# A change to a kernel

A Trainium2 kernel in Tile. Each change is traced through the code before it is run; then its result is given, and at the end why.

## The inputs

From the reference program:

~~~python
D_MODEL = 1024
BATCH = 1
SEQ = 512
DEPTH = 1
GRID_W = 64
CTX_LEN = 256
D_MIX = D_MODEL
GLA_WIDTH = D_MIX // 2
POOL_WIDTH = D_MIX - GLA_WIDTH
GLA_HEADS = 4
GLA_DV = GLA_WIDTH // GLA_HEADS
GLA_DK = GLA_DV // 2
GLA_QK = GLA_HEADS * GLA_DK
GATE_RANK = 16
GATE_NORMALIZER = 16.0
GLA_CHUNK = 64
POOL_GROUPS = 4
POOL_GC = POOL_WIDTH // POOL_GROUPS
POOL_WINDOWS = (2, 4, 8, 16)
N_EXPERTS = 32
TOP_K = 4
D_FF = D_MODEL
SWIGLU_LIMIT = 7.0
SWIGLU_ALPHA = 1.702
EXPERT_BLOCK = 128
N_MOD = 6
EPS = 1e-6
D_IN = 2 * GLA_QK + 2 * GLA_WIDTH + 2 * GATE_RANK + POOL_WIDTH
SPLIT_POINTS = (GLA_QK, 2 * GLA_QK, 2 * GLA_QK + GLA_WIDTH, 2 * GLA_QK + 2 * GLA_WIDTH,
                2 * GLA_QK + 2 * GLA_WIDTH + GATE_RANK, 2 * GLA_QK + 2 * GLA_WIDTH + 2 * GATE_RANK)
CHUNK = 64
D_MIX_2 = D_MODEL
N_GROUPS = 4
GW = D_MIX_2 // N_GROUPS
HEAD_DIM = 64
N_HEADS_GROUP = GW // HEAD_DIM
ATTN_LEFT_CHUNKS = 8
N_BAND = ATTN_LEFT_CHUNKS + 1
REL_CLIP = 256
NEG_INF = -1e30
def setup_inputs(seed=0):
    out = dict(first_inputs(seed))
    for name, value in second_inputs(seed + 1).items():
        if name != "x":
            out[name + "_2"] = value
    return out
def setup_inputs(seed=0):
    import zlib
    import numpy as np
    out = dict(_drawn_inputs(seed))
    spreads = {}
    factors = {'norm_mix_w': 3.553,
     'gla_norm_w': 6.421,
     'b_router': 20.713,
     'b_gu': 33.716,
     'b_down': 39.03,
     'attn_rel_bias_2': 2.909,
     'rwkv_w2_2': 4.448,
     'rwkv_a0_2': 2.799,
     'rwkv_ln_b_2': 5.35,
     'lru_ba_2': 64.0,
     'lru_bx_2': 41.637,
     'norm_mlp_w': 8.0}
    for name, (base, spread) in spreads.items():
        noise = np.random.default_rng([zlib.crc32(name.encode()), seed]).standard_normal(out[name].shape)
        drawn = base * np.exp(spread * noise) if base else spread * noise
        out[name] = __import__('jax').numpy.asarray(drawn.astype(out[name].dtype))
    for name, factor in factors.items():
        out[name] = (out[name] * factor).astype(out[name].dtype)
    return out
~~~

## The kernel

This version passes the check below. Parts that the changes do not touch are left out, as marked.

~~~python
from collections import deque
from contextlib import ExitStack
import numpy as np
import concourse.bass as bass
import concourse.tile as tile
from concourse import mybir
from concourse._compat import with_exitstack
F32 = mybir.dt.float32
F32R = mybir.dt.float32r
F16 = mybir.dt.float16
BF16 = mybir.dt.bfloat16
I32 = mybir.dt.int32
# ... lines 13 to 16 left out
PSUM = bass.MemoryType.PSUM
DRAM = bass.MemoryType.DRAM
P = 128
T = 512
D = 1024
KD = D // P
NT = T // P
TC = 256
NTC = TC // P
TA = T + TC
NE = 32
FF = 1024
# ... lines 29 to 34 stand in the diff
WIN2_ORDER = (2560, 2048, 1792, 2304, 768, 1536, 1024, 1280, 0, 256, 512, 2688, 2944)
SMALLS = [
    ("cvec", 16), ("b_ada", 48), ("norm_mix_w", 8), ("b_gk", 4), ("gla_norm_w", 1), ("pool_scale", 4),
    ("lb_logits", 2), ("hgrn_norm", 2), ("mu", 7), ("w0", 2), ("a0", 2),
    ("k_k", 2), ("k_a", 2), ("r_k", 2), ("ln_w", 2), ("ln_b", 2), ("conv_w", 8), ("conv_b", 2), ("ba", 2),
# ... lines 40 to 56 left out
CONSTS2 = [(f"lv{l}", 64) for l in LEVELS] + [("m_lt", 64), ("m_le", 64), ("blk", 128)]
# ... lines 58 to 63 left out
def shape_consts2():
# ... lines 65 to 71 left out
    c["blk"] = np.arange(128)[:, None] // 64 == np.arange(128)[None, :] // 64
    return np.ascontiguousarray(np.concatenate([np.asarray(c[n], np.float32) for n, _ in CONSTS2], axis=1))
# ... lines 74 to 81 left out
    same = (s // 64) == (t // 64)
# ... lines 83 to 94 left out
def pool_consts():
    rows, cols = T // 64, 64
    out = np.zeros((4, T, T), np.float32)
    def one(n, w):
        pos = np.arange(n)
        lo = w // 2
# ... lines 101 to 107 left out
        mc, cc = one(cols, w)
# ... lines 109 to 111 left out
def smalls_layout(i):
    def cm(v):
# ... lines 114 to 138 left out
class Ring:
    def __init__(self, nc):
        self.nc = nc
        self.free, self.live, self.limit = deque(), deque(), {}
        self.plan, self.tiles, self.issued = [], {}, 0
    def extend(self, pool, n, prefix=None):
        self.limit[id(pool)] = prefix
        for _ in range(n):
# ... lines 147 to 149 left out
    def fill(self):
        while self.issued < len(self.plan) and self.free:
            pool = self.free.popleft()
            key, shape, src = self.plan[self.issued]
# ... lines 154 to 156 left out
            t = pool.tile(shape, F32, tag="ring", name=f"w_{self.issued}")
# ... lines 158 to 161 left out
    def get(self, key):
        self.fill()
        return self.tiles[key]
    def done(self, n=1):
        for _ in range(n):
# ... lines 167 to 170 left out
def tile_blocks(ctx, tc, A, out, taps=None, stop=None):
    nc = tc.nc
    V, S, G, PE = nc.vector, nc.scalar, nc.gpsimd, nc.tensor
    uid = [0]
    def tl(pool, shape, dt=F32, tag=None, bufs=None):
        uid[0] += 1
        kw = {}
        if bufs is not None:
            kw["bufs"] = bufs
        return pool.tile(shape, dt, tag=tag, name=f"{tag}_{uid[0]}", **kw)
# ... lines 181 to 183 left out
    def mm(o, l, r, start, stop):
        PE.matmul(o, l, r, start=start, stop=stop, skip_group_check=True)
    def rsqrt(pool, y, x, scale, eps, n):
        m = tl(pool, [P, n], F32, "rsq_m", 2)
        V.tensor_scalar(m, x, scale, eps, op0=ALU.mult, op1=ALU.add)
        h = tl(pool, [P, n], I32, "rsq_h", 2)
        V.tensor_scalar(h, m.bitcast(I32), 1, None, op0=ALU.arith_shift_right)
# ... lines 191 to 199 left out
    ringp = ctx.enter_context(tc.tile_pool(name="ringp", bufs=NRING, side="right"))
# ... lines 201 to 212 left out
    def SM(n, j=None):
        a, b = SOFF[n]
        return sm[:, a:b] if j is None else sm[:, a + j:a + j + 1]
    ring = Ring(nc)
    ring.extend(ringp, NRING)
    crp = ctx.enter_context(ExitStack())
    prp = crp.enter_context(tc.tile_pool(name="prp", bufs=NFIRST, side="right", reuse_waits="tile"))
# ... lines 220 to 267 left out
    def split(pool, src, tag, bufs, shape=None):
        shape = list(shape or src.shape)
        hi = tl(pool, shape, F32R, tag + "h", bufs)
        lo = tl(pool, shape, F32R, tag + "l", bufs)
        S.copy(hi, src)
        V.tensor_tensor(lo, src, hi.bitcast(F32), op=ALU.subtract)
        return hi, lo
# ... lines 275 to 277 left out
    with ExitStack() as c1:
        ps = c1.enter_context(tc.tile_pool(name="ps1", bufs=8, space=PSUM))
        def bank(shape=None, bufs=None):
            return tl(ps, shape or [P, 512], F32, "bank")
        def ada_rest(pool, rows, half):
# ... lines 283 to 296 left out
            for q in range(4):
                pq = bank()
                mm(pq, ones, acc[:, q * 512:(q + 1) * 512], True, True)
                hs = slice((q % 2) * 512, (q % 2) * 512 + 512)
# ... lines 301 to 306 left out
        with ExitStack() as c2:
            with ExitStack() as c3:
                px = c3.enter_context(tc.tile_pool(name="px", bufs=1, side="right", reuse_waits="tile"))
# ... lines 310 to 320 left out
                for i in range(6):
                    junk = tl(pn, [P, D], BF16, "junk", 2)
                    src = xt[:, i, :] if i < NT else ct[:, i - NT, :]
# ... lines 324 to 341 left out
                for i in range(6):
                    src = xt[:, i, :] if i < NT else ct[:, i - NT, :]
# ... lines 344 to 358 left out
                pg = c2.enter_context(tc.tile_pool(name="pg", bufs=1, reuse_waits="tile"))
# ... lines 360 to 370 left out
                def wblk(a, w):
                    hi = tl(px, [P, KD, 256], F32R, "wbh", 2)
                    lo = tl(px, [P, KD, 256], F32R, "wbl", 2)
                    src = ring.get(("win", a))
# ... lines 375 to 399 left out
                hi, lo = wblk(256, 256)
                for b in range(2):
                    cm_gemm(hi, lo, b * P, XC, lambda acc, t0, n, b=b: S.copy(qk[f"k{b}"][:, t0:t0 + n], acc[:, :n]))
                for half in range(2):
                    hi, lo = wblk(512 + 256 * half, 256)
                    tm_gemm(hi, lo, [4, 5, 0, 1, 2, 3],
                            lambda acc, i, half=half: S.copy(vt[:, i, half * 256:half * 256 + 256], acc[:, :256]))
                hi, lo = wblk(0, 256)
# ... lines 408 to 410 left out
                hi, lo = wblk(1536, 128)
                cm_gemm(hi, lo, 0, XC, lambda acc, t0, n: S.copy(r_sb[:, t0:t0 + n], acc[0:32, :n]))
                for half in range(2):
                    hi, lo = wblk(1568 + 256 * half, 256)
                    tm_gemm(hi, lo, range(NT),
                            lambda acc, i, half=half: S.copy(plt[:, i, half * 256:half * 256 + 256], acc[:, :256]))
                for half in range(2):
                    hi, lo = wblk(1024 + 256 * half, 256)
# ... lines 419 to 429 left out
            pmix = c1.enter_context(tc.tile_pool(name="pmix", bufs=1, side="right", reuse_waits="tile"))
            mix = tl(pmix, [P, KD, T], F32, "mix")
            with tc.tile_pool(name="ppool", bufs=1, reuse_waits="tile") as pq_:
# ... lines 433 to 445 left out
            pl = c2.enter_context(tc.tile_pool(name="pl", bufs=1, reuse_waits="tile"))
# ... lines 447 to 451 left out
            for j in range(4):
                e = tl(pl, [P, TA], F32, f"cum{j}", 1)
                m = tl(pl, [P, TA], F32, "gm", 4)
                for (t0, n) in ((0, T), (T, TC)):
                    pz = bank()
# ... lines 457 to 472 left out
            at = [tl(pl, [P, NT, P], F32, f"at{dr}", 1) for dr in range(2)]
# ... lines 474 to 476 left out
            for pr in range(2):
                for j in (pr, 2 + pr):
# ... lines 479 to 487 left out
                    qi = tl(pl, [P, T], F32, "qi", 3)
                    dm = tl(pl, [P, T], F32, "gt2", 2)
                    kl = tl(pl, [P, TA], F32, "gm", 4)
# ... lines 491 to 502 left out
                    klt = tl(pl, [P, 6, P], F32, "klt", 2)
# ... lines 504 to 536 left out
                for hh in range(2):
                    h = 2 * pr + hh
                    rw = slice(hh * 64, hh * 64 + 64)
# ... lines 540 to 547 left out
                    po = bank()
                    first = True
                    for i in range(NT):
# ... lines 551 to 553 left out
                        first = False
# ... lines 555 to 560 left out
                    sq = tl(pl, [P, T], F32, "gt2", 2)
# ... lines 562 to 569 left out
        prow = c1.enter_context(tc.tile_pool(name="prow", bufs=1, side="right", reuse_waits="tile"))
# ... lines 571 to 574 left out
        with tc.tile_pool(name="pada", bufs=1, reuse_waits="tile") as pada:
# ... lines 576 to 580 left out
        prt = cr.enter_context(tc.tile_pool(name="prt", bufs=1, reuse_waits="tile"))
# ... lines 582 to 596 left out
        with tc.tile_pool(name="pwo", bufs=1, reuse_waits="tile") as pw:
# ... lines 598 to 629 left out
            for i in range(NT):
# ... lines 631 to 659 left out
                nm = tl(pw, [P, 1], F32, "nm", 2)
# ... lines 661 to 694 left out
            cmx = tl(pw, [P, 4], F32, "cmx")
# ... lines 696 to 703 left out
    with ExitStack() as c1:
        prg = c1.enter_context(tc.tile_pool(name="prg", bufs=NMOE, side="right", reuse_waits="tile"))
        ring.extend(prg, NMOE, ("gu", "dn"))
        pe = c1.enter_context(tc.tile_pool(name="pe", bufs=1, reuse_waits="tile"))
        ps = c1.enter_context(tc.tile_pool(name="ps2", bufs=1, space=PSUM, reuse_waits="tile"))
# ... lines 709 to 712 left out
        for n in range(3):
            braw = tl(pe, [P, FF], F32, "yout", 2)[0:NE]
            src = A["b_gu"][:, n * FF:(n + 1) * FF] if n < 2 else A["b_down"]
# ... lines 716 to 724 left out
        def tr_bank(shape=None):
# ... lines 726 to 817 left out
    with tc.If(nr > 0):
        with tc.tile_pool(name="pov", bufs=1) as pv, tc.tile_pool(name="psv", bufs=1, space=PSUM) as pz:
            pmc = tl(pv, [P, NE, NT], F16, "pmc")
            V.tensor_copy(pmc, pm16)
            with tc.For_i(0, nr, 1):
                V.tensor_scalar(pmc, pmc, -float(P), None, op0=ALU.add)
                with tc.For_i(0, NE, 1) as ev:
# ... lines 825 to 850 left out
                    def turned(src, tag):
                        t = tl(pv, [P, KD, P], F32, tag)
                        for hf in range(2):
# ... lines 854 to 857 left out
                            S.copy(t[:, hf * 4:hf * 4 + 4, :], p4.rearrange("p (k c) -> p k c", c=P))
                        return t
                    xT = turned(xg, "xT")
                    pgu = tl(pz, [P, 2 * FF], F32, "pgu")
# ... lines 862 to 878 left out
                    pdn = tl(pz, [P, D], F32, "pdn")
# ... lines 880 to 891 left out
    if True:
        if stop == "moe":
            for nm, t_ in (("y", y_dram),):
                if taps and nm in taps:
                    nc.sync.dma_start(taps[nm], t_)
            return
    x2_dram = tl(dram, [T, D], F32, "x2_dram")
    cgo = ctx.enter_context(ExitStack())
# ... lines 900 to 905 stand in the diff
    hl_ = tl(phT, [P, KD, T], F32R, "h2l")
    def transposed(pool, bank, src, dst_h, dst_l, i):
        ts = slice(i * P, (i + 1) * P)
        for hf in range(2):
            pt = bank()
            for k in range(4):
                PE.transpose(pt[:, k * P:(k + 1) * P], src[:, (hf * 4 + k) * P:(hf * 4 + k + 1) * P], ident)
            p3 = pt.rearrange("p (k c) -> p k c", c=P)
            ks = slice(hf * 4, hf * 4 + 4)
            S.copy(dst_h[:, ks, ts], p3)
            V.tensor_tensor(dst_l[:, ks, ts], p3, dst_h[:, ks, ts].bitcast(F32), op=ALU.subtract)
    with tc.tile_pool(name="pf", bufs=1, reuse_waits="tile") as pf, \
            tc.tile_pool(name="psf", bufs=1, space=PSUM, reuse_waits="tile") as psf:
# ... lines 919 to 922 left out
        for i in range(NT):
# ... lines 924 to 946 left out
            transposed(pf, lambda: tl(psf, [P, 512], F32, "tr", 4), t, hh_, hl_, i)
    tap("h2h", hh_.bitcast(F32))
    tap("h2l", hl_.bitcast(F32))
# ... lines 950 to 952 left out
    ck = ctx.enter_context(ExitStack())
    pk = ck.enter_context(tc.tile_pool(name="pk", bufs=1, reuse_waits="tile"))
# ... lines 955 to 959 left out
    def C2(n):
        return cs2[:, COFF2[n][0]:COFF2[n][1]]
# ... lines 962 to 964 left out
        return ap.rearrange("p (n c) -> p n c", c=P)
    def hs(hh):
        return slice(hh * 64, hh * 64 + 64)
# ... lines 968 to 980 stand in the diff
    pwb = cwb.enter_context(tc.tile_pool(name="pwb", bufs=1, side="right", reuse_waits="tile"))
    prx = ctx.enter_context(ExitStack())
    pr = prx.enter_context(tc.tile_pool(name="prw", bufs=1, reuse_waits="tile"))
    def gemms():
        blocks = []
        for a in WIN2_ORDER:
            w = 128 if a == 2560 else 256
            for b in range(w // P):
# ... lines 989 to 1008 stand in the diff
            yield
    def received(cb, acc):
        if 14 <= cb < 21:
            j = cb - 14
# ... lines 1013 to 1022 stand in the diff
            G.memset(x[:, 0:3], 0.0)
            S.copy(x[:, 3:T + 3], acc)
            gin[cb] = x
        else:
# ... lines 1027 to 1029 left out
            else:
                S.copy(t, acc)
            gin[cb] = t
    KAPPA = float(np.exp(-0.5))
# ... lines 1034 to 1042 stand in the diff
        bs = slice(b * P, (b + 1) * P)
        if b == 0:
            lora = tl(pw, [P, 256], F32, "lora")
            nc.scalar.dma_start(lora, A["lora"])
            gin["lora"] = lora
            S.activation(lo[0:32], lo[0:32], AF.Tanh)
            S.activation(lo[64:128], lo[64:128], AF.Sigmoid)
        lora = gin["lora"]
        sg, av = wide("sg"), wide("av")
        pz = bk()
        mm(pz, lora[0:32, bs], lo[0:32, :], True, True)
        S.activation(sg, pz, AF.Sigmoid, bias=SM("w0", b))
# ... lines 1055 to 1064 stand in the diff
        cs3 = c64(cs)
        V.tensor_tensor(phi[:, 0:7], cs3[:, 0:7, 63], cs3[:, 0:7, 31], op=ALU.subtract)
        V.tensor_tensor(phi[:, 0:7], phi[:, 0:7], cs3[:, 1:8, 31], op=ALU.add)
        S.activation(phi[:, 0:7], phi[:, 0:7], AF.Exp, scale=-KAPPA)
        ep = wide("ep")
        V.tensor_tensor(c64(ep), cs3, cs3[:, :, 31:32].broadcast_to([P, 8, 64]), op=ALU.subtract)
        V.tensor_tensor(sg, ep, sg, op=ALU.subtract)
        S.activation(sg, sg, AF.Exp, scale=-KAPPA)
        S.activation(cs, ep, AF.Exp, scale=KAPPA)
        S.activation(ep, ep, AF.Exp, scale=-KAPPA)
# ... lines 1075 to 1081 stand in the diff
        for i in range(NT):
            mm(pz[:, i], sq[:, i * P:(i + 1) * P], C2("blk")[:, 0:P:64], True, True)
        n8, r8 = tl(pw, [P, 8], F32, "n8", 2), tl(pw, [P, 8], F32, "r8", 2)
        V.tensor_scalar(n8, pz.rearrange("p n h -> p (n h)"), 1e-24, None, op0=ALU.max)
        rsqrt(pw, r8, n8, 1.0, 0.0, 8)
        yield
        V.tensor_scalar(sq, av, -1.0, SM("k_a", b), op0=ALU.add, op1=ALU.mult)
        k2 = k_
        V.scalar_tensor_tensor(k2, sq, 1.0, k_, op0=ALU.add, op1=ALU.mult)
        kt = wide("kt")
        V.tensor_tensor(kt, k2, cs, op=ALU.mult)
# ... lines 1093 to 1100 stand in the diff
                mm(pz[hs(hh), i * P:(i + 1) * P], r8[:, 2 * i + hh:2 * i + hh + 1].broadcast_to([P, 64]), ident, True, True)
        V.tensor_tensor(kk, kk, pz, op=ALU.mult)
        ar = tl(pw, [P, NT, 2, P], F32, "ar", 1)
# ... lines 1104 to 1110 stand in the diff
        lk = tl(pw, [P, 2, NT, 2, 64], F32, "lk", 1)
        m2 = cs2[:, COFF2["m_lt"][0]:COFF2["m_le"][1]].rearrange("p (z c) -> p z c", z=2)
        for src, dst in ((bt, lb), (kt, lk)):
            pl4 = [bk([P, NT, 2, 64]) for _ in range(2)]
            for i in range(NT):
                for cc in range(2):
                    for hh in range(2):
                        mm(pl4[hh][hs(cc), i], src[hs(hh), i * P + cc * 64:i * P + cc * 64 + 64],
                           ar[hs(hh), i, :, hs(cc)], True, True)
# ... lines 1120 to 1123 left out
        ktm, vtm = (tl(pw, [P, NT, P], F32, n, 1) for n in ("ktm", "vtm"))
        while 18 + b not in gin:
            yield
        v_ = gin[18 + b]
        for n, src in enumerate((None, bt, kt, v_)):
            pt = bk()
            for i in range(NT):
                PE.transpose(pt[:, i * P:(i + 1) * P], ar[:, i, 0, :] if n == 0 else src[:, i * P:(i + 1) * P], ident)
            if n == 2:
                S.copy(ktm, t128(pt))
            elif n == 3:
                S.copy(vtm, t128(pt))
            else:
                pv = pt.rearrange("p (n h c) -> p h n c", h=2, c=64)
                for hh in range(2):
# ... lines 1139 to 1153 stand in the diff
                for cc in range(2):
                    mm(o[hs(cc), n], l[hs(cc), n], r[hs(cc), n], True, True)
        def nxt(l):
            nl = sq8("tA")
            V.tensor_tensor(nl, nab, lvl(l), op=ALU.mult)
            return nl
        xt_ = sq8("kt")
        V.tensor_tensor(xt_, nab, lvl(1), op=ALU.mult)
        V.tensor_tensor(xt_, xt_, C("id64").unsqueeze(1).broadcast_to([P, 8, 64]), op=ALU.add)
        nl = nxt(2)
        pt = bk([P, 8, 64])
        for n in range(8):
            for cc in range(2):
                mm(pt[hs(cc), n], xt_[hs(cc), n], C("id64")[hs(cc)], True, True)
        x_ = sq8("bt")
        S.copy(x_, pt)
        yield
        for l in (2, 4, 8, 16, 32):
            pu = bk([P, 8, 64])
            each(pu, nl, x_)
            us = sq8("tA")
            S.copy(us, pu)
# ... lines 1176 to 1178 left out
            py = bk([P, 8, 64])
            each(py, us, xt_)
            if l < 32:
                px_ = bk([P, 8, 64])
# ... lines 1183 to 1186 left out
        every = [(hh, i, cc) for i in range(NT) for hh in range(2) for cc in range(2)]
        pg_ = bk([P, 2, NT, 64])
        for hh, i, cc in every:
            mm(pg_[hs(cc), hh, i], lk[hs(cc), hh, i, 0], vtm[hs(cc), i, hs(hh)], True, True)
        S.copy(rr[:, :, :, 64:128], pg_)
        yield
        xv = xt_.rearrange("p (h n) c -> p h n c", h=2)
        pw2 = [bk([P, NT, P]) for _ in range(2)]
        for hh, i, cc in every:
            mm(pw2[hh][hs(cc), i], xv[hs(cc), hh, i], rr[hs(cc), hh, i], True, True)
        wu = tl(pw, [P, 2, NT, P], F32, "wu", 1)
        for hh in range(2):
            S.copy(wu[:, hh], pw2[hh])
        yield
# ... lines 1201 to 1223 stand in the diff
        py0 = bk([P, 2, NT, 64])
# ... lines 1225 to 1231 stand in the diff
            pc_ = bk([P, 64])
            for hh in range(2):
                mm(pc_[hs(hh)], gt[hs(hh), c // 2, c % 2], ms[hs(hh), c // 2, c % 2], True, True)
            V.scalar_tensor_tensor(ms[:, (c + 1) // 2, (c + 1) % 2], pc_, phi[:, c:c + 1], hp[:, c // 2, c % 2],
                                   op0=ALU.mult, op1=ALU.add)
            yield
        pyi = [bk([P, NT, 64]) for _ in range(2)]
        for hh, i, cc in every:
# ... lines 1240 to 1245 stand in the diff
        V.tensor_reduce(s8, y8, axis=AX.X, op=ALU.add)
        V.tensor_scalar(s8, s8, 1.0 / 64, None, op0=ALU.mult)
        V.tensor_tensor(y8, y8, s8.unsqueeze(2).broadcast_to([P, 8, 64]), op=ALU.subtract)
        sq = sq8("tA")
        S.activation(sq, y8, AF.Square)
        v8, r8 = tl(pw, [P, 8], F32, "n8", 2), tl(pw, [P, 8], F32, "r8", 2)
        V.tensor_reduce(v8, sq, axis=AX.X, op=ALU.add)
        rsqrt(pw, r8, v8, 1.0 / 64, 64e-5, 8)
        V.tensor_tensor(y8, y8, r8.unsqueeze(2).broadcast_to([P, 8, 64]), op=ALU.mult)
        yield
        pt = bk()
        for i in range(NT):
# ... lines 1258 to 1264 stand in the diff
        G.memset(lg_w, 0.0)
        for n in range(4):
            nc.scalar.dma_start(lg_w[hs(n % 2), n // 2, 0, hs(n % 2)], A["lru_wa_2"][n])
            nc.scalar.dma_start(lg_w[hs(n % 2), n // 2, 1, hs(n % 2)], A["lru_wx_2"][n])
        sp_ = tl(pw, [P, 4], F32, "sp_")
        S.activation(sp_[:, 0:2], SM("lam"), AF.Abs)
        S.activation(sp_[:, 0:2], sp_[:, 0:2], AF.Exp, scale=-1.0)
        S.activation(sp_[:, 0:2], sp_[:, 0:2], AF.Ln, bias=1.0)
        V.tensor_scalar(sp_[:, 2:4], SM("lam"), -1.0, 0.0, op0=ALU.mult, op1=ALU.max)
        V.tensor_tensor(sp_[:, 0:2], sp_[:, 0:2], sp_[:, 2:4], op=ALU.add)
        V.tensor_scalar(sp_[:, 0:2], sp_[:, 0:2], -8.0, None, op0=ALU.mult)
        for b in range(2):
            while 23 + b not in gin:
                yield
            x, g = gin[21 + b], gin[23 + b]
            cv, gr, gi, em = (tl(pw, [P, T], F32, n, 1) for n in ("cv", "gr", "gi", "em"))
            V.tensor_scalar(cv, x[:, 0:T], SM("conv_w", b), SM("conv_b", b), op0=ALU.mult, op1=ALU.add)
            for j in range(1, 4):
                V.scalar_tensor_tensor(cv, x[:, j:j + T], SM("conv_w", 2 * j + b), cv, op0=ALU.mult, op1=ALU.add)
            yield
            for z, (dst, bias) in enumerate(((gr, "ba"), (gi, "bx"))):
                pz = ba()
                mm(pz, lg_w[:, b, z, :], cv, True, True)
                S.activation(dst, pz, AF.Sigmoid, bias=SM(bias, b))
# ... lines 1289 to 1309 left out
    def hgrn(pw, lead):
        while 11 not in gin:
            yield
        lbt = tl(pw, [P, 8], F32, "lbt")
        lgt = SM("lb_logits")
        V.tensor_tensor(lbt[:, 0:2], lgt, lgt, op=ALU.subtract)
# ... lines 1316 to 1318 left out
        V.tensor_tensor(lbt[:, 2:4], lbt[:, 0:2], lbt[:, 0:2], op=ALU.subtract)
        V.tensor_scalar(lbt[:, 4:6], lbt[:, 2:4], 0.0, None, op0=ALU.max)
        V.tensor_scalar(lbt[:, 6:8], lbt[:, 4:6], -1.0, 1.0, op0=ALU.mult, op1=ALU.add)
        def wide(nm, bufs=1):
            return tl(pw, [P, T], F32, nm, bufs)
# ... lines 1324 to 1330 stand in the diff
            V.tensor_scalar(e2, e2, 3e38, lbt[:, 4 + b:5 + b], op0=ALU.min, op1=ALU.mult)
            e1s.append(e1)
            e2s.append(e2)
        for b in range(2):
            pt = ba()
            for i in range(NT):
                PE.transpose(pt[:, i * P:(i + 1) * P], gin[10 + b][:, i * P:(i + 1) * P], ident)
            S.copy(gin[10 + b], pt)
        yield
        for b in range(2):
            S.activation(e1s[b], e1s[b], AF.Ln, bias=1.0)
            S.activation(e2s[b], e2s[b], AF.Ln, bias=1.0)
# ... lines 1343 to 1349 stand in the diff
            S.activation(ky, ky, AF.Exp)
            V.tensor_tensor_scan(f, C("scan0")[:, 0:T], cm, 0.0, op0=ALU.mult, op1=ALU.add)
            S.mul(ky, ky, lbt[:, 6 + b:7 + b])
            cms.append(f)
            kys.append(ky)
            yield
        every = [(z, i, r) for i in range(NT) for z in range(2) for r in range(2)]
        def pair(b):
# ... lines 1358 to 1367 stand in the diff
                qv = q.rearrange("p (n h c) -> p n h c", h=2, c=l)
                nb = T // (2 * l)
                ref = cv[:, :, 0, l - 1:l].broadcast_to([P, nb, l])
                V.tensor_tensor(zv[:, :, 0], ref, cv[:, :, 0], op=ALU.subtract)
                V.tensor_tensor(zv[:, :, 1], cv[:, :, 1], ref, op=ALU.subtract)
# ... lines 1373 to 1375 left out
                return z, z, C2(f"lv{l}")
            nxt = ky, q, C("id64")
            for l in LEVELS + (None,):
                lk, rq, mk = nxt
                for z, i, hh in every:
                    cc = z ^ hh
                    sl = slice(i * P + cc * 64, i * P + cc * 64 + 64)
                    mm(bank[hs(cc), z, i], lk[hs(hh), sl], rq[hs(hh), sl], True, True)
# ... lines 1384 to 1386 left out
                mk = mk.bitcast(I32).unsqueeze(1).broadcast_to([P, NT, 64])
                for z in range(2):
                    V.copy_predicated(atb[:, z], mk, bank[:, z])
# ... lines 1390 to 1396 stand in the diff
            S.activation(kl, kl, AF.Exp)
            V.tensor_tensor(kl, kl, ky, op=ALU.mult)
# ... lines 1399 to 1405 stand in the diff
            S.copy(klt, t128(pt))
            yield
# ... lines 1408 to 1418 stand in the diff
                    for hh in range(2):
# ... lines 1420 to 1426 stand in the diff
                V.scalar_tensor_tensor(sv[:, (c + 1) // 2, (c + 1) % 2], sv[:, c // 2, c % 2], dec[:, c:c + 1],
                                       u[:, c // 2, c % 2], op0=ALU.mult, op1=ALU.add)
            yield
            for z, i, hh in every:
                cc = z ^ hh
                sl = slice(i * P + cc * 64, i * P + cc * 64 + 64)
                mm(bank[hs(cc), z, i], qi[hs(hh), sl], sv[hs(hh), i, cc], True, True)
            for z in range(2):
                for cc in range(2):
                    V.tensor_tensor(oh_[hs(cc), z ^ cc], bank[hs(cc), z], oh_[hs(cc), z ^ cc], op=ALU.add)
# ... lines 1437 to 1443 stand in the diff
            V.tensor_tensor(o8, o8, r8.unsqueeze(2).broadcast_to([P, 8, 64]), op=ALU.mult)
            yield
            pt = ba()
            for i in range(NT):
                PE.transpose(pt[:, i * P:(i + 1) * P], o[:, i].rearrange("p h c -> p (h c)"), ident)
            g = gin[12 + b]
            V.scalar_tensor_tensor(g, pt, SM("hgrn_norm", b), g, op0=ALU.mult, op1=ALU.mult)
# ... lines 1451 to 1453 left out
        for _ in range(lead):
            next(one)
            yield
        live = [one, two]
        while live:
            for g in list(live):
# ... lines 1460 to 1473 stand in the diff
            yield
        todo = [(i, h) for i in range(NT) for h in range(4)]
# ... lines 1476 to 1482 stand in the diff
            nm = tl(pw, [P, 3], F32, "anm", 3)
            V.tensor_reduce(nm[:, 0:1], s_[:, :n], axis=AX.X, op=ALU.max)
            V.tensor_scalar(nm[:, 0:1], nm[:, 0:1], -1.0, None, op0=ALU.mult)
            S.activation(s_[:, :n], s_[:, :n], AF.Exp, bias=nm[:, 0:1], accum_out=nm[:, 1:2])
            V.reciprocal(nm[:, 2:3], nm[:, 1:2])
            live[i, h] = s_, nm
        scores(0, 0)
        ya = None
        for t, (i, h) in enumerate(todo):
            if t + 1 < len(todo):
                scores(*todo[t + 1])
# ... lines 1494 to 1506 stand in the diff
                ya = tl(pw, [P, 256], F32, "ya", 2)
# ... lines 1508 to 1514 stand in the diff
                    S.copy(gin[z][:, i * P:(i + 1) * P], pt[:, z])
                    mixt[z] = gin[z]
    def together(*gens):
        gens = list(gens)
        while gens:
            for g in list(gens):
                for _ in range(g[1]):
                    if next(g[0], StopIteration) is StopIteration:
                        gens.remove(g)
                        break
    def first(a, rate, others):
        n = 0.0
        for _ in a:
            n += 1.0
            while n >= rate:
                n -= rate
                for o in others:
                    next(o, None)
# ... lines 1533 to 1547 stand in the diff
    if stop == "mixers":
        for k in range(KD):
            if taps:
                nc.sync.dma_start(taps["mix2"][:, k], mixt[k])
        return
    ps = ctx.enter_context(tc.tile_pool(name="ps4", bufs=8, space=PSUM, reuse_waits="tile"))
    def bk(shape=None):
        return tl(ps, shape or [P, 512], F32, "b", 8)
    with ExitStack() as c1:
        pmh = c1.enter_context(tc.tile_pool(name="pmh", bufs=1, reuse_waits="tile"))
        mh = tl(pmh, [P, KD, T], F32R, "m2h")
        ml = tl(pmh, [P, KD, T], F32R, "m2l")
        for k in range(KD):
            S.copy(mh[:, k, :], mixt[k])
            V.tensor_tensor(ml[:, k, :], mixt[k], mh[:, k, :].bitcast(F32), op=ALU.subtract)
        h3h, h3l = mh, ml
        cgo.close()
        po_ = c1.enter_context(tc.tile_pool(name="po", bufs=1, reuse_waits="tile"))
        x3 = tl(po_, [P, NT, D], F32, "x3")
        with tc.tile_pool(name="pp", bufs=1, reuse_waits="tile") as pw:
# ... lines 1568 to 1573 left out
            for nh in range(2):
                for j in range(2):
                    wo.append(split(pw, ring.get(("wout2", nh, j)), "w2o", 4))
                    ring.done()
            def project(i):
                ts = slice(i * P, (i + 1) * P)
                acc = [bk() for _ in range(2)]
# ... lines 1581 to 1614 left out
        pm = c1.enter_context(tc.tile_pool(name="pm", bufs=1, reuse_waits="tile"))
# ... lines 1616 to 1618 left out
        for q in range(NQ):
            dh = tl(pm, [P, 4, T], F32R, "dh", 2)
            dl = tl(pm, [P, 4, T], F32R, "dl", 2)
            for z in range(2):
                src = ring.get(("w1", q, z))
# ... lines 1624 to 1638 left out
            for z in range(2):
                src = ring.get(("w2", q, z))
# ... lines 1641 to 1695 left out
~~~

## The check

Each version is built for the chip and then run in the instruction-level simulator with its race detector on. The run must end, and the outputs must be finite and agree with the reference within bounds. A version can fail by a data race, a semaphore race, a deadlock, NaN or inf, wrong values, a read of memory that it has not written, or a refusal by the build. The simulator fills memory that was never written with NaN and refuses most reads of bytes that still belong to an earlier tile. Tile gives a tile its slot at its first write; tiles of one tag take their slots in the order in which the code first writes them, while other ready work may be reordered; a deadlock over slots is found when the kernel is built. The race detector takes semaphore waits and drains, with what follows from them, as order. Queue order serves between TensorE's matmuls and transposes, except in the row-tile case below; on another engine it does not order a compute instruction's write after an earlier compute instruction's read, whatever the distance. It also counts as data races, when nothing orders them, two engines on one PSUM bank and 32-partition quadrant, reads included; two matmuls from different row tiles of one tiling mode into one bank and quadrant; and two Pool instructions in which different Q7 cores both read or both write the same 16 partitions, the cores being counted from each operand's start partition. A wait on an engine's compute instruction covers its earlier compute instructions. Most reads of SBUF or PSUM bytes last written under another tensor's name are refused, padding included.

## Change 1, to the kernel above

~~~diff
--- before.py
+++ after.py
@@ -29,6 +29,7 @@
 NRING = 2
 NFIRST = 4
 GEMM_RATE = 1.5
+NTA = 5
 NEX = NE
 NMOE = 10
 NHI = 3
@@ -900,6 +901,7 @@
     pgo = cgo.enter_context(tc.tile_pool(name="pgo", bufs=1, side="right", reuse_waits="tile"))
     cmx = ctx.enter_context(ExitStack())
     phg = cmx.enter_context(tc.tile_pool(name="phg", bufs=1, side="right", reuse_waits="tile"))
+    patn = cmx.enter_context(tc.tile_pool(name="patn", bufs=1, side="right", reuse_waits="tile"))
     cph = ctx.enter_context(ExitStack())
     phT = cph.enter_context(tc.tile_pool(name="phT", bufs=1, side="right", reuse_waits="tile"))
     hh_ = tl(phT, [P, KD, T], F32R, "h2h")
@@ -968,13 +970,13 @@
     psm = ctx.enter_context(ExitStack())
     ps = psm.enter_context(tc.tile_pool(name="ps3", bufs=1, space=PSUM, reuse_waits="tile"))
     def bk(shape=None):
-        return tl(ps, shape or [P, 512], F32, "r", 3)
+        return tl(ps, shape or [P, 512], F32, "r", 2)
     pgm = ctx.enter_context(ExitStack())
     psg = pgm.enter_context(tc.tile_pool(name="psg", bufs=1, space=PSUM, reuse_waits="tile"))
     def bg(shape=None):
         return tl(psg, shape or [P, 512], F32, "g", 2)
     def ba(shape=None):
-        return tl(ps, shape or [P, 512], F32, "a", 1)
+        return tl(ps, shape or [P, 512], F32, "a", 2)
     psA = tl(ps, [P, 2, 2, 256], F32, "h", 1)
     gin = {}
     cwb = ctx.enter_context(ExitStack())
@@ -989,20 +991,34 @@
                 blocks.append((a, b, b == w // P - 1))
         def prepared(n):
             a, b, last = blocks[n]
-            h, l = split(pwb, ring.get(("win2", a))[:, :, b * P:(b + 1) * P], "wb", 2)
+            src = ring.get(("win2", a))
+            r = []
+            for z in range(2):
+                r.append(split(pwb, src[:, 4 * z:4 * z + 4, b * P:(b + 1) * P], "wb", 3))
+                yield r
             if last:
                 ring.done()
-            return h, l
-        cur = prepared(0)
+        def halves():
+            for n in range(len(blocks)):
+                yield from prepared(n)
+        ahead = halves()
+        queue = deque()
+        def more():
+            r = next(ahead, None)
+            if r is not None:
+                queue.append(r[-1])
+        more()
+        more()
         for n, (a, b, _) in enumerate(blocks):
-            h, l = cur
             acc = bg()
             for k in range(KD):
-                mm(acc, h[:, k, :], hh_[:, k, :], k == 0, False)
-                mm(acc, h[:, k, :], hl_[:, k, :], False, False)
-                mm(acc, l[:, k, :], hh_[:, k, :], False, k == KD - 1)
-                if k == 1 and n + 1 < len(blocks):
-                    cur = prepared(n + 1)
+                if k % 4 == 0:
+                    h, l = queue.popleft()
+                mm(acc, h[:, k % 4, :], hh_[:, k, :], k == 0, False)
+                mm(acc, h[:, k % 4, :], hl_[:, k, :], False, False)
+                mm(acc, l[:, k % 4, :], hh_[:, k, :], False, k == KD - 1)
+                if k % 4 == 1:
+                    more()
                 if k % 2 and k < KD - 1:
                     yield
             received(a // P + b, acc)
@@ -1013,10 +1029,9 @@
             pc = tl(pr, [P, T + 1], F32, "pc", 2)
             G.memset(pc[:, 0:1], 0.0)
             S.copy(pc[:, 1:T + 1], acc)
-            d = tl(pr, [P, T], F32, "tA", 6)
-            V.tensor_tensor(d, pc[:, 0:T], pc[:, 1:T + 1], op=ALU.subtract)
             x = tl(pr, [P, T], F32, f"xs{j}")
-            V.scalar_tensor_tensor(x, d, SM("mu", j), pc[:, 1:T + 1], op0=ALU.mult, op1=ALU.add)
+            V.tensor_tensor(x, pc[:, 0:T], pc[:, 1:T + 1], op=ALU.subtract)
+            V.scalar_tensor_tensor(x, x, SM("mu", j), pc[:, 1:T + 1], op0=ALU.mult, op1=ALU.add)
             gin[cb] = x
         elif cb in (21, 22):
             x = tl(pgo, [P, T + 3], F32, f"in{cb}")
@@ -1034,9 +1049,9 @@
     def rwkv(b):
         pw = pr
         def wide(nm):
-            if nm in ("bt", "kt", "bv", "gv"):
+            if nm in ("bt", "kt"):
                 return tl(pw, [P, T], F32, nm, 1)
-            return tl(pw, [P, T], F32, "tA", 6)
+            return tl(pw, [P, T], F32, "tA", NTA)
         while 20 not in gin:
             yield
         lo = gin[20]
@@ -1055,10 +1070,6 @@
         pz = bk()
         mm(pz, lora[32:64, bs], lo[32:64, :], True, True)
         S.activation(av, pz, AF.Sigmoid, bias=SM("a0", b))
-        gv = wide("gv")
-        pz = bk()
-        mm(pz, lora[64:128, bs], lo[64:128, :], True, True)
-        S.copy(gv, pz)
         cs = wide("cs")
         V.tensor_tensor_scan(cs, C("scan0")[:, 0:T], sg, 0.0, op0=ALU.mult, op1=ALU.add)
         phi = tl(pw, [P, 8], F32, "phi", 2)
@@ -1075,7 +1086,7 @@
         while 16 + b not in gin:
             yield
         k_ = gin[16 + b]
-        kk, sq = wide("kk"), wide("sq")
+        kk, sq = wide("bt"), wide("sq")
         S.mul(kk, k_, SM("k_k", b))
         S.activation(sq, kk, AF.Square)
         pz = bk([P, NT, 2])
@@ -1093,8 +1104,6 @@
         while 14 + b not in gin:
             yield
         r_ = gin[14 + b]
-        bv = wide("bv")
-        V.scalar_tensor_tensor(bv, r_, SM("r_k", b), k2, op0=ALU.mult, op1=ALU.mult)
         pz = bk()
         for i in range(NT):
             for hh in range(2):
@@ -1104,7 +1113,7 @@
         V.scalar_tensor_tensor(ar[:, :, 0, :], t128(kk), -1.0, t128(sg), op0=ALU.mult, op1=ALU.mult)
         V.tensor_tensor(ar[:, :, 1, :], t128(r_), t128(ep), op=ALU.mult)
         V.tensor_tensor(kk, kk, av, op=ALU.mult)
-        bt = wide("bt")
+        bt = kk
         V.tensor_tensor(bt, kk, cs, op=ALU.mult)
         yield
         lb = tl(pw, [P, 2, NT, 3, 64], F32, "lb", 1)
@@ -1139,15 +1148,11 @@
                     S.copy(rr[:, hh, :, 0:64] if n == 0 else lb[:, hh, :, 2, :], pv[:, hh])
             if n == 1:
                 yield
-        pz = bk()
-        mm(pz, C2("blk"), bv, True, True)
-        V.tensor_tensor(bv, pz, v_, op=ALU.mult)
-        S.activation(bv, bv, AF.Identity, bias=SM("ln_b", b))
         nab = lb.rearrange("p h n z c -> p (h n) z c")[:, :, 0, :]
         def lvl(l):
             return C2(f"lv{l}").unsqueeze(1).broadcast_to([P, 8, 64])
         def sq8(nm, bufs=1):
-            t = tl(pw, [P, T], F32, nm, 6 if nm == "tA" else bufs)
+            t = tl(pw, [P, T], F32, nm, NTA if nm == "tA" else bufs)
             return t.rearrange("p (n c) -> p n c", c=64)
         def each(o, l, r):
             for n in range(8):
@@ -1201,23 +1206,23 @@
         pyg = [bk([P, NT, 2, 64]) for _ in range(2)]
         for hh, i, cc in every:
             mm(pyg[cc][hs(hh), i], wu[hs(cc), hh, i, 0:64], lb[hs(cc), hh, i, 1:3], True, True)
-        phh = [bk([P, NT, 64]) for _ in range(2)]
-        for hh, i, cc in every:
-            mm(phh[cc][hs(hh), i], lb[hs(cc), hh, i, 2], wu[hs(cc), hh, i, 64:128], True, False)
-            mm(phh[cc][hs(hh), i], ktm[hs(cc), i, hs(hh)], vtm[hs(cc), i, hs(hh)], False, True)
-        yrt = tl(pw, [P, NT, P], F32, "tA", 6)
-        gt = tl(pw, [P, NT, 2, 64], F32, "tA", 6)
+        yrt = tl(pw, [P, NT, P], F32, "tA", NTA)
+        gt = tl(pw, [P, NT, 2, 64], F32, "tA", NTA)
         hp = tl(pw, [P, NT, 2, 64], F32, "bt", 1)
         ms = tl(pw, [P, NT, 2, 64], F32, "kt", 1)
         id4 = C("id64").unsqueeze(1).broadcast_to([P, NT, 64])
         ph2 = phi.rearrange("p (n z) -> p n z", z=2)
         for cc in range(2):
             V.tensor_tensor(gt[:, :, cc], pyg[cc][:, :, 1], id4, op=ALU.add)
+            V.tensor_tensor(yrt[:, :, hs(cc)], pyg[cc][:, :, 0], ar[:, :, 1, hs(cc)], op=ALU.add)
+        phh = [bk([P, NT, 64]) for _ in range(2)]
+        for hh, i, cc in every:
+            mm(phh[cc][hs(hh), i], lb[hs(cc), hh, i, 2], wu[hs(cc), hh, i, 64:128], True, False)
+            mm(phh[cc][hs(hh), i], ktm[hs(cc), i, hs(hh)], vtm[hs(cc), i, hs(hh)], False, True)
+        for cc in range(2):
             n1 = NT - cc
             V.tensor_tensor(hp[:, 0:n1, cc], phh[cc][:, 0:n1], ph2[:, 0:n1, cc:cc + 1].broadcast_to([P, n1, 64]),
                             op=ALU.mult)
-        for cc in range(2):
-            V.tensor_tensor(yrt[:, :, hs(cc)], pyg[cc][:, :, 0], ar[:, :, 1, hs(cc)], op=ALU.add)
         V.memset(ms[:, 0, 0], 0.0)
         V.tensor_copy(ms[:, 0, 1], hp[:, 0, 0])
         yield
@@ -1225,7 +1230,7 @@
         for hh, i, cc in every:
             mm(py0[hs(cc), hh, i], lb[hs(cc), hh, i, 1], wu[hs(cc), hh, i, 64:128], True, False)
             mm(py0[hs(cc), hh, i], lk[hs(cc), hh, i, 1], vtm[hs(cc), i, hs(hh)], False, True)
-        y = tl(pw, [P, NT, 2, 64], F32, "tA", 6)
+        y = tl(pw, [P, NT, 2, 64], F32, "tA", NTA)
         yh = y.rearrange("p n h c -> p h n c")
         S.copy(yh, py0)
         for c in range(1, 7):
@@ -1240,6 +1245,13 @@
             mm(pyi[hh][hs(cc), i], yrt[hs(hh), i, hs(cc)], ms[hs(hh), i, cc], True, True)
         for hh in range(2):
             V.tensor_tensor(y[:, :, hh], pyi[hh], y[:, :, hh], op=ALU.add)
+        yield
+        bv = wide("bv")
+        V.scalar_tensor_tensor(bv, r_, SM("r_k", b), k2, op0=ALU.mult, op1=ALU.mult)
+        pz = bk()
+        mm(pz, C2("blk"), bv, True, True)
+        V.tensor_tensor(bv, pz, v_, op=ALU.mult)
+        S.activation(bv, bv, AF.Identity, bias=SM("ln_b", b))
         yield
         y8 = y.rearrange("p n h c -> p (n h) c")
         s8 = tl(pw, [P, 8], F32, "n8", 2)
@@ -1258,7 +1270,9 @@
             PE.transpose(pt[:, i * P:(i + 1) * P], y[:, i].rearrange("p h c -> p (h c)"), ident)
         m = mixt[4 + b]
         V.scalar_tensor_tensor(m, pt, SM("ln_w", b), bv, op0=ALU.mult, op1=ALU.add)
-        V.tensor_tensor(m, m, gv, op=ALU.mult)
+        pz = bk()
+        mm(pz, lora[64:128, bs], lo[64:128, :], True, True)
+        V.tensor_tensor(m, pz, m, op=ALU.mult)
         yield
     def lru(pw):
         lg_w = tl(pw, [P, 2, 2, P], F32, "lg_w")
@@ -1324,7 +1338,7 @@
         cms, kys, e1s, e2s = [], [], [], []
         for b in range(2):
             f = gin[8 + b]
-            e1, e2 = wide("e1", 2), wide("e2", 2)
+            e1, e2 = wide(f"hz{b}", 2), wide(f"hz{b}", 2)
             S.activation(e1, f, AF.Abs)
             S.activation(e1, e1, AF.Exp, scale=-1.0)
             S.activation(e2, f, AF.Exp, scale=-1.0)
@@ -1343,7 +1357,7 @@
         yield
         for b in range(2):
             f, e1, e2 = gin[8 + b], e1s[b], e2s[b]
-            cm, ky = wide("cm", 2), wide("ky", 2)
+            cm, ky = wide(f"cm{b}"), wide(f"ky{b}")
             V.scalar_tensor_tensor(cm, f, 0.0, e1, op0=ALU.min, op1=ALU.subtract)
             V.tensor_tensor(ky, cm, f, op=ALU.subtract)
             V.tensor_tensor(cm, cm, e2, op=ALU.add)
@@ -1358,10 +1372,10 @@
             q, cm, ky = gin[6 + b], cms[b], kys[b]
             itm = t128(gin[10 + b])
             bank = psA[:, :, b].rearrange("p z (n c) -> p z n c", c=64)
-            atb = tl(pw, [P, 2, NT, 64], F32, "hat", 2)
+            atb = tl(pw, [P, 2, NT, 64], F32, f"hat{b}", 1)
             G.memset(atb, 0.0)
             def scaled(l):
-                z = tl(pw, [P, T], F32, "hz", 4)
+                z = wide(f"hz{b}", 2)
                 zv = z.rearrange("p (n h c) -> p n h c", h=2, c=l)
                 cv = cm.rearrange("p (n h c) -> p n h c", h=2, c=l)
                 kv = ky.rearrange("p (n h c) -> p n h c", h=2, c=l)
@@ -1390,7 +1404,7 @@
                 if l != LEVELS[-1]:
                     yield
             cm3 = c64(cm)
-            qi, kl = wide("e1", 2), wide("e2", 2)
+            qi, kl = wide(f"hz{b}", 2), wide(f"hz{b}", 2)
             S.activation(qi, cm, AF.Exp)
             V.tensor_tensor(qi, qi, q, op=ALU.mult)
             V.tensor_tensor(c64(kl), cm3[:, :, 63:64].broadcast_to([P, 8, 64]), cm3, op=ALU.subtract)
@@ -1399,7 +1413,7 @@
             dec = tl(pw, [P, 8], F32, "hdec", 2)
             S.activation(dec, cm3[:, :, 63], AF.Exp)
             yield
-            klt = tl(pw, [P, NT, P], F32, "cm", 2)
+            klt = tl(pw, [P, NT, P], F32, f"cm{b}", 1)
             pt = ba()
             for i in range(NT):
                 PE.transpose(pt[:, i * P:(i + 1) * P], kl[:, i * P:(i + 1) * P], ident)
@@ -1408,11 +1422,11 @@
             pa = ba([P, 2, NT, 64])
             for z, i, cc in every:
                 mm(pa[hs(cc), z ^ cc, i], atb[hs(cc), z, i], itm[hs(cc), i, hs(z ^ cc)], True, True)
-            o = wide("ky", 2).rearrange("p (n h c) -> p n h c", h=2, c=64)
+            o = gin[8 + b].rearrange("p (n h c) -> p n h c", h=2, c=64)
             oh_ = o.rearrange("p n h c -> p h n c")
             S.copy(oh_, pa)
             yield
-            u = tl(pw, [P, NT, 2, 64], F32, "hz", 4)
+            u = tl(pw, [P, NT, 2, 64], F32, f"hat{b}", 1)
             for cc in range(2):
                 pu = ba([P, NT, 64])
                 for i in range(NT):
@@ -1420,7 +1434,7 @@
                         mm(pu[hs(hh), i], klt[hs(cc), i, hs(hh)], itm[hs(cc), i, hs(hh)], True, True)
                 S.copy(u[:, :, cc], pu)
                 yield
-            sv = tl(pw, [P, NT, 2, 64], F32, "hz", 4)
+            sv = tl(pw, [P, NT, 2, 64], F32, f"ky{b}", 1)
             V.memset(sv[:, 0, 0], 0.0)
             V.tensor_copy(sv[:, 0, 1], u[:, 0, 0])
             for c in range(1, 7):
@@ -1437,7 +1451,7 @@
             yield
             o8 = o.rearrange("p n h c -> p (n h) c")
             s8, r8 = tl(pw, [P, 8], F32, "hs8", 2), tl(pw, [P, 8], F32, "hr8", 2)
-            sq = wide("e1", 2).rearrange("p (n c) -> p n c", c=64)
+            sq = wide(f"hat{b}").rearrange("p (n c) -> p n c", c=64)
             S.activation(sq, o8, AF.Square)
             V.tensor_reduce(s8, sq, axis=AX.X, op=ALU.add)
             rsqrt(pw, r8, s8, 1.0 / 64, 1e-6, 8)
@@ -1460,14 +1474,14 @@
                 if next(g, StopIteration) is StopIteration:
                     live.remove(g)
                 yield
-    def attn(pw, bt):
+    def attn(pw):
         strip = tl(pw, [P, 4, T], F32, "strip")
         nc.scalar.dma_start(strip, A["relb"])
         G.memset(strip[0:64, :, 448:512], -1e30)
         while 5 not in gin:
             yield
         for z in range(2):
-            pt = bt()
+            pt = ba()
             for i in range(NT):
                 PE.transpose(pt[:, i * P:(i + 1) * P], gin[4 + z][:, i * P:(i + 1) * P], ident)
             S.copy(gin[4 + z], pt)
@@ -1476,7 +1490,7 @@
         live = {}
         def scores(i, h):
             n = (i + 1) * P
-            pS = bt()
+            pS = ba()
             mm(pS[:, :n], gin[h // 2][hs(h % 2), i * P:(i + 1) * P], gin[2 + h // 2][hs(h % 2), 0:n], True, True)
             s_ = tl(pw, [P, T], F32, "asc", 2)
             V.scalar_tensor_tensor(s_[:, :n], pS[:, :n], 0.125, strip[:, h, T - n:T], op0=ALU.mult, op1=ALU.add)
@@ -1494,13 +1508,13 @@
             yield
             s_, nm = live.pop((i, h))
             n = (i + 1) * P
-            pt = bt()
+            pt = ba()
             for j in range(i + 1):
                 PE.transpose(pt[:, j * P:(j + 1) * P], s_[:, j * P:(j + 1) * P], ident)
-            eT = tl(pw, [P, T], F32, "aeT", 2)
+            eT = tl(pw, [P, T], F32, "aeT", 1)
             S.copy(eT[:, :n], pt[:, :n])
             yield
-            po = bt([P, 64])
+            po = ba([P, 64])
             for j in range(i + 1):
                 mm(po, eT[:, j * P:(j + 1) * P], gin[4 + h // 2][:, j * P + (h % 2) * 64:j * P + (h % 2) * 64 + 64], j == 0, j == i)
             if h == 0:
@@ -1508,7 +1522,7 @@
             S.activation(ya[:, h * 64:h * 64 + 64], po, AF.Copy, scale=nm[:, 2:3])
             yield
             if h == 3:
-                pt = bt([P, 2, P])
+                pt = ba([P, 2, P])
                 for z in range(2):
                     PE.transpose(pt[:, z], ya[:, z * P:(z + 1) * P], ident)
                 for z in range(2):
@@ -1533,15 +1547,13 @@
     def both():
         yield from rwkv(0)
         yield from rwkv(1)
-    rw, hg = both(), hgrn(phg, 0)
-    first(gemms(), GEMM_RATE, (rw, hg, hg))
+    rw, hg, at = both(), hgrn(phg, 0), attn(patn)
+    first(gemms(), GEMM_RATE, (rw, hg, at))
     cwb.close()
     cph.close()
     pgm.close()
-    with tc.tile_pool(name="patn", bufs=1, side="right", reuse_waits="tile") as patn, \
-            tc.tile_pool(name="plru", bufs=1, side="right", reuse_waits="tile") as plru, \
-            tc.tile_pool(name="pst", bufs=1, space=PSUM, reuse_waits="tile") as pst:
-        together((rw, 1), (hg, 2), (attn(patn, lambda shape=None: tl(pst, shape or [P, 512], F32, "t", 2)), 1), (lru(plru), 1))
+    with tc.tile_pool(name="plru", bufs=1, side="right", reuse_waits="tile") as plru:
+        together((rw, 1), (hg, 2), (at, 1), (lru(plru), 1))
     cmx.close()
     prx.close()
     psm.close()
~~~

### Trace

1. Hunks, in order.
- `NTA = 5`: depth of tag "tA".
- `patn` opens on `cmx`, before `phT`.
- PSUM tag "r" goes from 3 to 2; "a" goes from 1 to 2.
- `gemms`: weights are split in halves [P,4,128], tags "wbh"/"wbl" with 3 slots; `ring.done()` sits behind a yield.
- `received`: `d` is dropped, `x` is computed in place.
- `wide`: "bv" falls under "tA"; `gv` goes.
- `kk` takes tag "bt" and `bt = kk`.
- `bv` moves behind `pyi`; the gate matmul moves to the end.
- `pyg` is read before `phh` is allocated.
- `hgrn`: tags `hz{b}` (2), `cm{b}`, `ky{b}`, `hat{b}` (1 each); `o` reuses `gin[8 + b]`.
- `attn` uses `ba()`, "aeT" has 1 slot.
- `attn` starts during `gemms`; pool `pst` goes.

2. PSUM space. "r" 2 banks, "a" 2, `psA` 2·2·256·4 = 4096 B = 2 banks, "g" 2. Total 8. The Trainium skill's "PSUM — Partial Sum Buffer" gives 8 banks of 2 KiB per partition, and the old count was 3+1+2+2 = 8 as well. It fits exactly.

3. Does "r" ever need three live banks? `pl4` takes 2; its readers are in lines 1120 to 1123, left out. `pw2` takes 2, copied into `wu` before the yield. `pyg` takes 2; `gt` and `yrt` read both before `phh = [bk(...)...]`, so the old four-bank overlap is gone. `phh` is read by `hp`. `py0` is copied by `S.copy(yh, py0)` before the first `pc_`. `pyi` takes 2, both added into `y`. In the level loop `pu` is freed by `S.copy(us, pu)`, then `py` and `px_` make 2; their readers are in lines 1183 to 1186, left out. Only `rwkv` calls `bk` here. No printed place holds three.

4. Gemm halves. There are 1 + 12·2 = 25 blocks, 50 halves. Two `more()` calls queue halves 0 and 1. Block 0: k=0 pops half 0, k=1 writes half 2 (third slot), k=4 pops half 1, k=5 writes half 3, which needs half 0's slot, last read at k=3. Block 12: pops 24 and 25, writes 26 and 27. Block 23 writes 48 and 49. Block 24 pops them; its k=1 `more()` resumes `prepared(24)`, runs the final `ring.done()` and gets `None`. Half z holds k = 4z..4z+3 and is indexed `k % 4`, matching `hh_[:, k, :]`. `r[-1]` is the newest pair. `done()` of a key runs after both splits and before the next `ring.get`, the order the ring needs. `start` is at k=0 only.

5. `received`. `V.tensor_tensor(x, pc[:, 0:T], pc[:, 1:T + 1])` writes all of `x`; the next line reads `x` and writes the same elements, unshifted. The shifted operands are in `pc`, which is not written. The value equals the old one.

6. Is 5 enough for "tA"? First phase: `sg`, `av`, `cs`, `ep`, `sq` = 5, since `kk` and `d` have left. All are last read by the `k2`, `ar`, `kk*av` and `bt` lines, before `nl = nxt(2)`. Last phase: `yrt`, `gt`, `y`, `bv`, `sq8("tA")` = 5 at most, and `yrt`, `gt` are finished once `pyi` is issued. Every `tl` of the tag passes `NTA`. For b=1, `sg` follows b=0's last reads.

7. Tag "bt", one slot: `kk` → `x_` → `hp` → next `kk`. `ar[:, :, 0, :]` reads `kk` before `kk*av` and `kk*cs` overwrite it in place. `bt` is last read by the n=1 transposes, ahead of `S.copy(x_, pt)`. `hp` is last read in trip c=6, before b=1's `S.mul(kk, ...)`. Each write follows the previous owner's final read in code order, so no cycle forms.

8. Moved `bv` and gate. `r_`, `k2` (that is `k_`) and `v_` are tiles `xs{j}` of `pr`; no printed line writes them between the old and new places. `lo[64:128]` gets its sigmoid once, at b=0, and `lora` persists. `V.tensor_tensor(bv, pz, v_)` and `V.tensor_tensor(m, pz, m)` have one PSUM input each, the limit that same page sets for VectorE. `pt` is consumed before `pz` is read, 2 banks. `mixt[4 + b]` is set in lines left out.

9. `hgrn` slots. `e1`, `e2` fill `hz{b}`; their last reads are the `cm` lines, before `pair(b)`. In the level loop the current `z` feeds the matmuls and the next takes the other slot; the third needs the first, whose matmuls came a trip earlier. The call of `scaled` is in lines 1384 to 1386, left out. `qi`, `kl` come after all level matmuls. `cm{b}` is last read by the scan, so `klt` finds it free. `hat{b}`: `atb` is last read by the `pa` matmuls, then `u` is written, last read at c=6, then `sq`. `ky{b}`: `kl*ky` precedes `V.memset(sv[:, 0, 0], 0.0)`. All are 2048 B. `sv` gets chunks 0 and 1 directly and 2..7 from c=1..6, all eight.

10. Does `o` destroy the cumulative sum? `cms.append(f)` makes `cm` in `pair` the tile `gin[8 + b]`, which `S.copy(oh_, pa)` now overwrites. The reads of `cm` are `scaled`, `qi`, `kl` and `dec`, the last being `S.activation(dec, cm3[:, :, 63], AF.Exp)`, two yields earlier. Later lines use `dec`, `qi`, `klt`, `itm`. It is one tile under one name, so Tile tracks the write after those reads. The copy covers all 512 columns.

11. Tag "a" shared by three generators. In `attn`, `pt`, `pS`, `pt`, `po` and the [P,2,P] `pt` each have their reader before the next yield; so do `pt`, `pa`, `pu` in `hgrn` and the printed `pz` of `lru`. No bank is held across another generator's turn. `pS` takes one 64-row matmul per tile; `pa` and `pu[cc]` keep their row use. "aeT" with one slot: `eT` of trip t is read by `po`'s matmuls before trip t+1 copies.

12. Early `attn`. `WIN2_ORDER` delivers columns 0, 256, 512 in that order, so `5 in gin` implies 0..4. `strip` is loaded, then masked from partition 0, before any score. `first` and `together` continue the same generator. The name `at` rebinds a list used only in the finished first phase.

13. SBUF. `patn` adds strip 8, asc 4, aeT 2, ya 2 KiB plus small tiles, about 16 KiB. Savings: "tA" 2, bv and gv 4, wb 16→12 = 4, `phg` 14→10 tiles = 8; 18 KiB. The gemm phase shrinks slightly. While `pf` is open the net is +8 KiB, with `pr` and `pwb` not yet open; that total cannot be formed. Close order `cwb`, `cph`, `plru`, `cmx` still unwinds the right side.

14. Weighing. No certain fault was found. Possible ones, in order: SBUF refusal in the `pf` phase, then a slot deadlock on "r" from readers left out. The riskiest new access is `S.copy(oh_, pa)` into `gin[8 + b]`, closed by the `dec` activation being the last read of `cm`. The version is expected to pass.

Verdict before the run: it passes the check (chance of passing: 82 in 100).

### Result

The version passed the check.

## Why change 1 passed

A near version deadlocked:

~~~text
DeadlockException: Deadlock detected!
Tile pc_2741_14435 (needed by I-14436, InstMemset from kernel.py::1030) is waiting for a slot of tag 'pc' of pool 'prw' (bufs=2); all of that tag's slots are held by pc_2718_14317, pc_2726_14357.
Tile tA_2704_14251 (needed by I-14253, InstActivation from kernel.py::1092) is waiting for a slot of tag 'tA' of pool 'prw' (bufs=5); all of that tag's slots are held by tA_2691_14201, tA_2692_14202, tA_2695_14209, tA_2697_14215, tA_2703_14250.
Tile g_2759_14521 (needed by I-14522, InstMatmult from kernel.py::186) is waiting for a slot of tag 'g' of pool 'psg' (bufs=2); all of that tag's slots are held by g_2729_14364, g_2746_14462.
[cut]
~~~

From that version to this one:

~~~diff
--- before.py
+++ after.py
@@ -1030,8 +1030,7 @@
             G.memset(pc[:, 0:1], 0.0)
             S.copy(pc[:, 1:T + 1], acc)
-            d = tl(pr, [P, T], F32, "tA", NTA)
-            V.tensor_tensor(d, pc[:, 0:T], pc[:, 1:T + 1], op=ALU.subtract)
             x = tl(pr, [P, T], F32, f"xs{j}")
-            V.scalar_tensor_tensor(x, d, SM("mu", j), pc[:, 1:T + 1], op0=ALU.mult, op1=ALU.add)
+            V.tensor_tensor(x, pc[:, 0:T], pc[:, 1:T + 1], op=ALU.subtract)
+            V.scalar_tensor_tensor(x, x, SM("mu", j), pc[:, 1:T + 1], op0=ALU.mult, op1=ALU.add)
             gin[cb] = x
         elif cb in (21, 22):
@@ -1088,5 +1087,5 @@
             yield
         k_ = gin[16 + b]
-        kk, sq = wide("kk"), wide("sq")
+        kk, sq = wide("bt"), wide("sq")
         S.mul(kk, k_, SM("k_k", b))
         S.activation(sq, kk, AF.Square)
@@ -1115,5 +1114,5 @@
         V.tensor_tensor(ar[:, :, 1, :], t128(r_), t128(ep), op=ALU.mult)
         V.tensor_tensor(kk, kk, av, op=ALU.mult)
-        bt = wide("bt")
+        bt = kk
         V.tensor_tensor(bt, kk, cs, op=ALU.mult)
         yield
~~~

The rule comes from the code: with `NTA = 5`, tag "tA" holds five live tiles, and a sixth gets a slot only after a holder's last read. In the first phase of `rwkv` the printed holders are `sg`, `av`, `cs`, `ep` and `sq`. The count stays at five because of `kk, sq = wide("bt"), wide("sq")` with `bt = kk`.

The near version had `wide("kk")`, which falls under "tA". Then `sg`, `av`, `cs`, `ep` and `kk` fill the slots, all last read at or after the `ar` lines. The last reads of `sg`, `av`, `cs` and `kk` need `r8` and so `sq`; the last read of `ep`, into `ar[:, :, 1, :]`, needs `r_`, which that version made through a `d` of tag "tA" written after `sq`. `S.activation(sq, kk, AF.Square)` can never get a slot. The message shows I-14253, an InstActivation, waiting on 'tA' (bufs=5); the message places it at kernel.py::1092, which in the diff above is this line.

The near version's `d` also drew on "tA". Its write waits as well, so `pc` is never read, the memset I-14436 gets no 'pc' slot, `S.copy(pc[:, 1:T + 1], acc)` cannot free a bank, and I-14522 waits on 'g'; this chain is likely. The earlier kernel had `kk` and `d` there too, protected by six slots: the five plus `sq`, with `d` taking the slot that `sq` leaves after the `k2` line. Either edit alone: not run. The pass settles nothing about the chip.

The trace in hindsight. Step 6 decided it: five "tA" tiles "since `kk` and `d` have left", which is the count the near version overran; step 7 closed the new use of "bt". The counts hold on recount: 8 banks, 25 blocks, 50 halves, 16 KiB added against 18 saved, 14 to 10 tiles in `phg`. Steps 3, 8 and 9 rested partly on left-out lines (readers of `pl4`, `py`, `px_`; `mixt`; the call of `scaled`), step 11 on the printed part of `lru` only, and step 13 could form no total. The result settles both doubts of step 14: SBUF fits while `pf` is open, and "r" needs no third bank.

To carry over. When a change lowers the slot count of a shared pool tag, list every tile of that tag from first write to last read, including tiles made by interleaved generators, and check that no write needs a slot whose holders' last reads all need that write or work that waits behind it.
